# A change to a kernel

A Trainium2 kernel in Tile. Each change is traced through the code before it is run; then its result is given, and at the end why.

## The inputs

From the reference program:

~~~python
D_MODEL = 1024
BATCH = 1
SEQ = 256
DEPTH = 4
CHUNK = 64
N_MIXERS = 3
HEAD_DIM = 64
N_HEADS = D_MODEL // HEAD_DIM
D_FF = -(-8 * D_MODEL // (3 * 256)) * 256
RMS_EPS = 1e-6
ROPE_THETA = 10000.0
RW_DECAY_LORA = max(32, int(round(1.8 * D_MODEL ** 0.5 / 32)) * 32)
RW_AAA_LORA = max(32, int(round(1.8 * D_MODEL ** 0.5 / 32)) * 32)
RW_MV_LORA = max(32, int(round(1.3 * D_MODEL ** 0.5 / 32)) * 32)
RW_GATE_LORA = max(32, int(round(0.6 * D_MODEL ** 0.8 / 32)) * 32)
RW_GN_EPS = HEAD_DIM * 1e-5
SB_QBLOCK = 128
DS_TOPK_MAX = 256
DS_IDX_HEADS = 8
DS_IDX_DIM = 64
DS_QBLOCK = CHUNK
DS_IN_WIDTH = 3 * D_MODEL + DS_IDX_HEADS * DS_IDX_DIM + DS_IDX_DIM + DS_IDX_HEADS
N_RWKV = (DEPTH + 2) // 3
N_SB = (DEPTH + 1) // 3
N_DSA = DEPTH // 3
kernel_name = 'hybrid_rwkv7_stickbreak_dsa'
~~~

The reference program's inputs, by name, type and shape:

~~~text
x: float32 [1, 256, 1024]
norm_mix: float32 [4, 1024]
norm_ffn: float32 [4, 1024]
ffn_w_gu: float32 [4, 1024, 5632]
ffn_w_down: float32 [4, 2816, 1024]
rw_mix: float32 [2, 6, 1024]
rw_w_rkv: float32 [2, 3, 1024, 1024]
rw_w0: float32 [2, 1024]
rw_w1: float32 [2, 1024, 64]
rw_w2: float32 [2, 64, 1024]
rw_a0: float32 [2, 1024]
rw_a1: float32 [2, 1024, 64]
rw_a2: float32 [2, 64, 1024]
rw_g1: float32 [2, 1024, 160]
rw_g2: float32 [2, 160, 1024]
rw_v0: float32 [1, 1024]
rw_v1: float32 [1, 1024, 32]
rw_v2: float32 [1, 32, 1024]
rw_k_k: float32 [2, 1024]
rw_k_a: float32 [2, 1024]
rw_r_k: float32 [2, 16, 64]
rw_ln_w: float32 [2, 1024]
rw_ln_b: float32 [2, 1024]
rw_w_out: float32 [2, 1024, 1024]
sb_w_qkv: float32 [1, 1024, 3072]
sb_w_out: float32 [1, 1024, 1024]
ds_w_in: float32 [1, 1024, 3656]
ds_q_norm: float32 [1, 64]
ds_k_norm: float32 [1, 64]
ds_w_out: float32 [1, 1024, 1024]
~~~

## The kernel

This version passes the check below. Parts that the changes do not touch are left out, as marked.

~~~python
import collections
import heapq
import math
import random
from contextlib import ExitStack
import numpy as np
import concourse.bass as bass
import concourse.tile as tile
from concourse import mybir
from concourse._compat import with_exitstack
F32 = mybir.dt.float32
F32R = mybir.dt.float32r
BF16 = mybir.dt.bfloat16
AF = mybir.ActivationFunctionType
ALU = mybir.AluOpType
AX = mybir.AxisListType
PSUM = bass.MemoryType.PSUM
DRAM = bass.MemoryType.DRAM
P = 128
S = 256
D = 1024
NC = D // P
NF = 11
C = 64
NCH = S // C
HD = 64
NIDX = 8
NSEL = 64
GRAN = 2048
PIECE = 1024
RAWS = 3
TS = 8
XMS = 4
NEG = -1.0e30
TINY_SS = 1e-24
DECAY = -math.exp(-0.5)
VECS = (
# ... lines 38 to 42 left out
VIDX = {n: i for i, n in enumerate(VECS)}
CONSTS = [("ident", 128), ("bones", 128), ("center", 128), ("twice", 128), ("mstrict", 64), ("mincl", 64),
          ("ntri", 128), ("nones", 128), ("msb", 128),
          ("rot", 128), ("dupi", 128), ("dupr", 128), ("cos", 256), ("sin", 256)]
COFF = {}
_o = 0
for _n, _w in CONSTS:
    COFF[_n] = (_o, _w)
    _o += _w
NCONST = _o
CSPLIT = [0, COFF["ntri"][0], COFF["rot"][0], NCONST]
class Region:
    def __init__(self, p0, p1, cols, width):
        self.p0, self.p1 = p0, p1
        cols = np.asarray(cols).ravel()
        self.lo, self.hi = int(cols.min()), int(cols.max()) + 1
        self.mask = None
        if len(cols) < self.hi - self.lo or len(np.unique(cols)) < self.hi - self.lo:
            self.mask = np.zeros(width, bool)
            self.mask[cols] = True
    def meets(self, o):
        if self.p0 >= o.p1 or o.p0 >= self.p1 or self.lo >= o.hi or o.lo >= self.hi:
            return False
        if self.mask is None and o.mask is None:
            return True
        lo, hi = max(self.lo, o.lo), min(self.hi, o.hi)
        a = True if self.mask is None else self.mask[lo:hi]
        b = True if o.mask is None else o.mask[lo:hi]
        return bool(np.any(a & b))
    def covers(self, o):
        return self.mask is None and self.p0 <= o.p0 and self.p1 >= o.p1 and self.lo <= o.lo and self.hi >= o.hi
class Buf:
    def __init__(self, pool, shape, dtype, group, name, kind):
        self.pool, self.shape, self.dtype, self.group, self.name, self.kind = pool, list(shape), dtype, group, name, kind
        self.width = int(np.prod(shape[1:]))
        self.writes, self.reads, self.ops, self.roots = [], [], [], []
        self.real = self.slot = None
    def view(self):
        return View(self, (), 0, self.shape[0], np.arange(self.width).reshape(self.shape[1:]), self.dtype)
    def get(self):
        if self.real is None:
            kw = {} if self.slot is None else {"tag": self.slot, "bufs": 1}
            self.real = self.pool.tile(self.shape, self.dtype, name=self.name, **kw)
        return self.real
class View:
    def __init__(self, buf, steps, p0, p1, cols, dtype):
        self.buf, self.steps, self.p0, self.p1, self.cols, self.dtype = buf, steps, p0, p1, cols, dtype
    def _with(self, step, p0=None, p1=None, cols=None, dtype=None):
        return View(self.buf, self.steps + (step,), self.p0 if p0 is None else p0, self.p1 if p1 is None else p1,
                    self.cols if cols is None else cols, dtype or self.dtype)
    def __getitem__(self, idx):
        if not isinstance(idx, tuple):
            idx = (idx,)
        step = ("get", idx)
        if self.buf.kind == "dram":
            return self._with(step)
        a, b, _ = idx[0].indices(self.p1 - self.p0)
        return self._with(step, self.p0 + a, self.p0 + b, self.cols[idx[1:]])
    def rearrange(self, pattern, **sizes):
        step = ("rearrange", pattern, sizes)
        if self.buf.kind == "dram":
            return self._with(step)
        def parse(text):
            side, group = [], None
            for tok in text.replace("(", " ( ").replace(")", " ) ").split():
                if tok == "(":
                    group = []
                elif tok == ")":
                    side, group = side + [group], None
                elif group is not None:
                    group.append(tok)
                else:
                    side.append([tok])
            return side
        left, right = map(parse, pattern.split("->"))
        dims = []
        for g, n in zip(left[1:], self.cols.shape):
            known = int(np.prod([sizes.get(t, 1) for t in g]))
            dims += [(t, sizes.get(t, n // known if len(g) > 1 else n)) for t in g]
        names = [t for t, _ in dims]
        c = self.cols.reshape([n for _, n in dims])
        c = c.transpose([names.index(t) for g in right[1:] for t in g])
        size = dict(dims)
        return self._with(step, cols=c.reshape([int(np.prod([size[t] for t in g])) for g in right[1:]]))
    def to_broadcast(self, shape):
        return self._with(("to_broadcast", list(shape)), cols=np.broadcast_to(self.cols, shape[1:]))
    def bitcast(self, dtype):
        return self._with(("bitcast", dtype), dtype=dtype)
    def real(self):
        ap = self.buf.get()
        for step, *args in self.steps:
            if step == "get":
                ap = ap[args[0]]
            elif step == "rearrange":
                ap = ap.rearrange(args[0], **args[1])
            else:
                ap = getattr(ap, step)(*args)
        return ap
    def region(self):
        if self.buf.kind != "sbuf":
            return Region(0, 1, [0], 1)
        return Region(self.p0, self.p1, self.cols, self.buf.width)
    @property
    def size(self):
        return int(self.cols.size) if self.buf.kind != "dram" else 0
class Op:
    def __init__(self, eng):
        self.eng, self.instrs, self.cost, self.table, self.cols = eng, [], 0.0, None, 0.0
        self.preds, self.succs, self.alts, self.warmer, self.parts, self.lead = set(), [], {}, False, False, None
        self.end, self.bufs, self.ns, self.lag = 0.0, [], 0.0, 0.0
class Queue:
    def __init__(self, plan, name):
        self.plan, self.name = plan, name
    def __getattr__(self, method):
        return lambda *args, **kw: self.plan.record(self.name, method, args, kw)
TABLES = {AF.Ln: "natural_log_exp_and_others", AF.Exp: "natural_log_exp_and_others", AF.Sigmoid: "sigmoid_and_others",
          AF.Tanh: "sigmoid_and_others", AF.Silu: "silu_and_others"}
ALTS = {("any", "copy"): [("scalar", "copy"), ("vector", "tensor_copy")],
        ("any", "tensor_tensor"): [("vector", "tensor_tensor")],
        ("any", "memset"): [("gpsimd", "memset"), ("vector", "memset")]}
FORMS = {
# ... lines 164 to 171 left out
WINDOW, BUSY = 3413.0, 3300.0
WARMERS = 2
ROW = 3
GAP = 1100.0
RESERVES = (1, 2, 3, 4, 5, 6)
ROUNDS = 16
GAPS = (0.0, 1e3, 2e3, 5e3, 1e4, 3e4, 1e5)
SEEDS, SIGMA = (), 400.0
WAIT = {"tensor": 85.0, "vector": 55.0, "scalar": 40.0, "gpsimd": 40.0, "sync": 0.0}
SPLITS = ('K', 'K')
FREE = ("raw", "xm")
FIRST = ("xb_0", "wh_0", "wh_1", "wh_2", "wl_0", "wl_1", "wl_2", "QC_0", "SZ_0", "PR_0", "s0_0", "s1_0", "SA_0")
LINE = 128
LEAD = {"xb_0": 32, "wh_0": 0, "SZ_0": 32}
BIAS = {"vector": 2.0}
ALPHA, MARGIN = 4.0, 2000.0
SWITCH = 95.0
STICK = 1000.0
FULL, PART, TINY, TRANS = 218.0, 81.0, 30.0, 109.0
LATENCY = {"tensor": 200, "scalar": 130, "vector": 130, "gpsimd": 110, "sync": 2000}
# ... lines 192 to 224 left out
def _columns(method, out, ins):
    w, x = ins[:2]
    if method == "transpose":
        return x.size
    if w.dtype != F32:
        return x.size
    return 4 * x.size * (w.p1 - w.p0) / P * min(1.0, w.size / P) if w.size > 32 else 0.0
class Plan:
    def __init__(self):
        self.ops, self.bufs, self.unit_op, self.groups, self.stage = [], [], None, {}, 0
    def queue(self, name):
        return Queue(self, name)
    def tile(self, pool, shape, dtype, group, name, kind="sbuf"):
        b = Buf(pool, shape, dtype, group, name, kind)
        self.bufs.append(b)
        return b.view()
    def unit(self, at_once=1, ns=0.0):
        plan = self
        class Unit:
            def __enter__(self):
                plan.unit_op = Op("tensor")
                plan.unit_op.ns = ns
            def __exit__(self, *_):
                op, plan.unit_op = plan.unit_op, None
                op.cost /= at_once
                op.cost = op.ns or op.cost
                plan._add(op)
        return Unit()
    def _add(self, op):
        op.preds.discard(op)
        op.idx, op.stage = len(self.ops), self.stage
        self.ops.append(op)
# ... lines 257 to 311 left out
    def after(self, op, preds):
        op.preds |= set(preds)
    def in_turn(self, since, *names):
        ops = [o for o in self.ops[since:] if o.eng == "tensor" and o.instrs[0][1][0].buf.name.startswith(names)]
        for o in ops[1:]:
            o.lead = ops[0]
    def _lead(self):
        for o in self.ops:
            if o.lead is not None:
                o.rank = o.lead.rank - 1e-3 * (o.idx - o.lead.idx)
# ... lines 322 to 333 left out
        load, table, now, before = None, None, [], []
# ... lines 335 to 350 left out
        at = {o: i for i, o in enumerate(order)}
# ... lines 352 to 377 left out
    def _fits(self, order):
        at = {o: i for i, o in enumerate(order)}
        for g, bufs in self.placed.items():
            last = [(-1.0, -1.0)] * self.counts.get(g, 1)
            for b in sorted(bufs, key=lambda b: min(at[o] for o in b.ops)):
                k = min(range(len(last)), key=lambda i: last[i][0])
                if last[k][1] > min(at[o] for o in b.ops):
                    return False
                last[k] = max(o.end for o in b.ops), max(at[o] for o in b.ops)
        return True
# ... lines 388 to 391 left out
        slots = {g: {k: 0.0 for k in range(counts[g])} for g in self.grouped}
# ... lines 393 to 398 left out
        def push(o):
            for e in o.alts or (o.eng,):
                heapq.heappush(pending[e], (o.at, o.idx, o))
# ... lines 402 to 418 left out
        def take(want):
            for b, k in want:
                del slots[b.group][k]
                b.slot = f"{b.group}_{k}"
        def release(o):
            for b in o.bufs:
                b.left -= 1
                b.free_at = max(b.free_at, o.end + LATENCY[o.eng])
                if not b.left:
                    slots[b.group][int(b.slot.rsplit("_", 1)[1])] = b.free_at
                    wake(b.group, b.free_at)
        def wake(g, at):
            again, blocked[g] = blocked[g], []
            for w in again:
                if w.start is None:
                    w.at = max(w.at, at)
                    push(w)
        def filled(t):
            while recent and recent[0][0] <= t - 2 * WINDOW:
                recent.popleft()
            return sum(c * max(0.0, min(1.0, (e - t + WINDOW) / d)) for e, d, c in recent)
        def keep_warm(t):
            nonlocal parts
            w = Op("tensor")
            t, parts = t + (SWITCH if parts else 0.0), False
            w.start, w.idx, w.warmer = t, -1, True
            w.cost = WARMERS * 109.0 * (2 if filled(t) < 0.8 * BUSY else 1)
            out.append(w)
            recent.append((t + w.cost, w.cost, WARMERS * 256.0))
            free["tensor"] = t + w.cost
        def elsewhere(o, e, t, rank):
            here = t + o.alts[e][1] * BIAS.get(e, 1.0)
            for x in o.alts:
                if x != e:
                    busy = sum(q.cost for r, _, q in ready[x] if q.start is None and q is not o and r < rank)
                    if max(free[x], t) + busy + o.alts[x][1] * BIAS.get(x, 1.0) + (60 if x == "gpsimd" else 0) < here:
                        return True
            return False
        def sooner(o, e, t):
            c = o.alts[e][1] if o.alts else o.cost
            for at, _, q in pending[e]:
                if at < t + c and q.start is None and q.rank > o.rank + MARGIN and t + c - at > ALPHA * (at - t):
                    return True
            return False
# ... lines 463 to 506 left out
        done, stalled, force, row = 0, {}, False, 0
# ... lines 508 to 581 left out
    def _run(self, counts, order, seeds=()):
        self._place(counts, order, seeds)
        for reserve in RESERVES:
            r = self._schedule(counts, reserve)
            if r is not None:
                break
        first = self._first() + [r[0]]
        return r, [b - a for a, b in zip(first, first[1:])]
    def _first(self):
        return [0.0] + [min(o.start for o in self.ops if o.stage == k and o.eng == "tensor") for k in range(1, self.stage + 1)]
# ... lines 592 to 636 left out
    def _lat(o, s):
        if o.eng == s.eng:
            return 0.0 if not o.instrs or o.eng in ("tensor", "sync") else 140.0 if o.eng == "scalar" else 125.0
        if o.eng == "sync":
            return 2000.0 + o.lag
        return LATENCY[o.eng]
    def emit(self, nc, counts, warmer):
        def real(a):
            return a.real() if isinstance(a, View) else a
        ops = self.schedule(counts)
        at = 0
        for tag in FIRST:
            b = next(b for b in sorted((b for b in self.bufs if b.slot == tag and b.ops), key=lambda b: min(o.start for o in b.ops)))
            pad = (LEAD.get(tag, at % LINE) - at) % LINE
            if pad:
                b.pool.tile([P, pad // 4], F32, name=f"lead_{tag}")
# ... lines 653 to 663 left out
def trunk(ctx: ExitStack, tc: tile.TileContext, xT_in, vecs_in, wts, lora_in, consts_in, id32_in, outT, order, layers=None):
    nc = tc.nc
    ctx.enter_context(tc.manual_schedule())
    sb = ctx.enter_context(tc.tile_pool(name="sb", bufs=1))
    psum = ctx.enter_context(tc.tile_pool(name="psum", bufs=1, space=PSUM))
    dram = ctx.enter_context(tc.tile_pool(name="dram", bufs=1, space=DRAM))
    plan = Plan()
    pe, dve, act, pool, sp = (plan.queue(n) for n in ("tensor", "vector", "scalar", "gpsimd", "sync"))
    anye = plan.queue("any")
    unit = plan.unit
    def T(shape, group=None, name="t", dtype=F32):
        return plan.tile(sb, [P] + list(shape), dtype, group, name)
    def t1(name):
        return T([S], "t", name)
    def t2(name, dtype=F32):
        return T([2, S], "t2", name, dtype)
    def bank(name, group="ps"):
        return plan.tile(psum, [P, 512], F32, group, name, "psum")
# ... lines 682 to 686 left out
    one = T([P], "t", "one")
# ... lines 688 to 691 left out
    ct = {}
    def load_consts(k, place=None):
        ct[k] = T([CSPLIT[k + 1] - CSPLIT[k]], None, f"consts{k}") if place is None else place
        sp.dma_start(ct[k], consts_in[:, CSPLIT[k]:CSPLIT[k + 1]])
    def consts0():
        load_consts(0)
        pool.tensor_copy(identb, cst("ident"))
        anye.copy(bonesr, cst("bones"))
    def cst(name):
        o, w = COFF[name]
        k = max(i for i in range(3) if CSPLIT[i] <= o)
        return ct[k][:, o - CSPLIT[k]:o - CSPLIT[k] + w]
    def vec(name, c):
        return vt[:, VIDX[name], c:c + 1]
# ... lines 706 to 720 left out
    def f(ap):
        return ap.bitcast(F32)
    def piece(key, raw=None, parts=None):
        i = len(order)
        order.append(key)
        r = T([PIECE], "raw", f"raw{i}") if raw is None else raw
        sp.dma_start(r, wts[i])
        h, l = (T([PIECE], "wh", f"wh{i}", F32R), T([PIECE], "wl", f"wl{i}", F32R)) if parts is None else parts
        anye.copy(h, r)
        dve.tensor_tensor(l, r, f(h), op=ALU.subtract)
        return h, l
    def raw_piece(key):
        i = len(order)
        order.append(key)
        r = T([PIECE], "raw", f"raw{i}")
        sp.dma_start(r, wts[i])
        return r
    def mm3(out, w, x, start, stop):
        (wh, wl), (xh, xl) = w, x
        pe.matmul(out, wh, xh, start=start, stop=False)
        pe.matmul(out, wh, xl, start=False, stop=False)
        pe.matmul(out, wl, xh, start=False, stop=stop)
    def split(h, l, src):
        anye.copy(h, src)
        dve.tensor_tensor(l, src, f(h), op=ALU.subtract)
    def exact(out, w, x, hl):
        split(hl[0], hl[1], x)
        with unit():
            pe.matmul(out, w, hl[0], start=True, stop=False)
            pe.matmul(out, w, hl[1], start=False, stop=True)
    def v3(t, n):
        return t.rearrange("p (k m) -> p k m", k=n)
    def ab(t):
        return t.rearrange("p (a b) -> p a b", a=2)
    def flat(t):
        return t.rearrange("p a b -> p (a b)")
    def add2(t, o, eng=anye):
        eng.copy(t, o[:, S:])
        dve.tensor_tensor(t, o[:, :S], t, op=ALU.add)
    def gemm1(key, x, name, group="g", raw=None, parts=None):
        out = bank(name, group)
        wh, wl = [v3(t, NC) for t in piece(key, raw, parts)]
        for c in range(NC):
            with unit():
                pe.matmul(out, wh[:, c], flat(x[:, c]), start=(c == 0), stop=False)
                pe.matmul(out[:, :S], wl[:, c], x[:, c, 0], start=False, stop=(c == NC - 1))
        return out
    def gemm2(key, xs, name):
        out = bank(name, "g")
        for c in range(NC):
            if c % 4 == 0:
                wh, wl = [v3(t, 4) for t in piece(key + (c // 4,))]
            with unit():
                for i in range(2):
                    sl = slice(i * P, (i + 1) * P)
                    mm3(out[:, i * S:(i + 1) * S], (wh[:, c % 4, sl], wl[:, c % 4, sl]), xs(c),
                        start=(c == 0 and i == 0), stop=(c == NC - 1 and i == 1))
        return out
# ... lines 779 to 822 left out
    def rsqrt_of(ss, w, name, scale, bias):
        m, a, r = t1(name + "m")[:, :w], t1(name + "a")[:, :w], t1(name)[:, :w]
        act.activation(a, ss, AF.Ln, bias=bias, scale=scale)
        log = plan.ops[-1]
        dve.tensor_scalar(m, ss, scale, 1e-6, op0=ALU.mult, op1=ALU.add)
        plan.after(plan.ops[-1], [log])
        act.activation(r, a, AF.Exp, scale=-0.5)
        act.activation(a, r, AF.Square)
        dve.scalar_tensor_tensor(a, a, -0.5, m, op0=ALU.mult, op1=ALU.mult)
        dve.scalar_tensor_tensor(r, a, 1.5, r, op0=ALU.add, op1=ALU.mult)
        return r
    def rstd_bcast(summed=False):
        if summed:
            ss = nstate["ss"]
        else:
            ss, sq = bank("ss"), t1("ssq")
            anye.tensor_tensor(sq, nstate["acc"][:, 0], nstate["acc"][:, 1], op=ALU.add)
            exact(ss[:, :S], onesr, sq, [T([S], "t", "ssr", F32R) for _ in range(2)])
        return rsqrt_of(ss[:, :S], S, "rstd", 1.0 / D, eps_rms)
    def rstd_col(rs):
        r, d = t1("rstdc")[:, :2], t1("rstdd")
        for tb in range(2):
            sl = slice(tb * P, (tb + 1) * P)
            dve.tensor_tensor(d[:, sl], rs[:, sl], cst("ident"), op=ALU.mult)
            act.activation(d[:, sl], d[:, sl], AF.Copy, accum_out=r[:, tb:tb + 1])
        return r
    def xg_of():
        x = nstate["xg"]
        return lambda c: (x[:, c, 0], x[:, c, 1])
    def ffn(layer, after):
        x = nstate["xg"]
        rsb = None
        hs = [v.rearrange("p (i k a s) -> p i k a s", i=n, k=2, a=2)
              for v, n in ((T([4096], g, "h", F32R), 4) for g in ("SA", "SZ", "PR"))]
        ring = T([6, PIECE], "QC", "wring", F32R)
        def place(n):
            return {"parts": (ring[:, n // 2 % 3], ring[:, 3 + n // 2 % 3]) if n % 2 else None}
        for i in range(NF):
# ... lines 861 to 865 left out
            if i == 0:
                rsb = rstd_bcast()[:, None, :].to_broadcast([P, 2, S])
            dve.tensor_tensor(gs, gs, rsb, op=ALU.mult)
            act.activation(gs, gs, AF.Silu)
# ... lines 870 to 875 left out
            h = hs[i // 4][:, i % 4]
            act.copy(h[:, :, 0], us)
            dve.tensor_tensor(h[:, :, 1], us, f(h[:, :, 0]), op=ALU.subtract)
        n, since = 0, len(plan.ops)
        for m in range(NC):
# ... lines 881 to 893 left out
            if m % 2:
                after(m // 2)
    halves = ((0, slice(0, 64), slice(64, 128)), (1, slice(64, 128), slice(0, 64)))
    def c4(ap):
        return ap.rearrange("p (c t) -> p c t", c=NCH)
    def c8(ap):
        return (flat(ap) if len(ap.cols.shape) == 2 else ap).rearrange("p (c t) -> p c t", c=2 * NCH)
    def pairs(t, p):
        t = t[:, p:p + 2]
        return t.rearrange("p n c t -> p (n c) t") if len(t.cols.shape) == 3 else t.rearrange("p n c k t -> p (n c) k t")
    def qc(ap):
        return ap.rearrange("p a b -> p (a b)")
    def rwkv(j, layer, after):
# ... lines 907 to 911 left out
        mu = t1("mu")[:, :4 * NC].rearrange("p (a i c) -> p a i c", a=2, i=2)
        g = vt[:, VIDX[f"nm{layer}"], :][:, None].to_broadcast([P, 2, NC])
        dve.tensor_tensor(mu[:, 1], vt[:, VIDX[f"mw{j}"]:VIDX[f"ma{j}"] + 1, :], g, op=ALU.mult)
        dve.tensor_tensor(mu[:, 0], g, mu[:, 1], op=ALU.subtract)
        w1a1 = [lw[:, o:o + 1024].rearrange("p (c i m) -> p c i m", c=NC, i=2) for o in (0, 4096, 5120)]
        for i in range(2):
            m = mu[:, i].rearrange("p i c -> p c i")[:, :, :, None].to_broadcast([P, NC, 2, 64])
            dve.tensor_tensor(w1a1[1 + i], w1a1[0], m, op=ALU.mult)
        la = bank("lora_in")
# ... lines 921 to 925 left out
        rs = rstd_bcast(True)
        pre, prx = T([4104], "SA", "pre"), T([2, NC, S], "SZ", "prx", F32R)
        h, dh = v3(pre[:, :NC * (S + 1)], NC), v3(pre[:, 2056:2056 + NC * S], NC)
        xr = [prx[:, i] for i in range(2)]
        sk, sk2, sv_ = [n in SPLITS[j] for n in "kKv"]
        kx = T([2, NC, S], "PR", "kx", F32R) if sk or sk2 else None
        xk = None if sk else T([NC, S], "s0" if sk2 or not sv_ else "PR", "xk")
        anye.memset(h[:, :, 0:1], 0.0)
        def mix(t, name, c):
            dve.scalar_tensor_tensor(t, dh[:, c, :], vec(f"{name}{j}", c), h[:, c, 1:], op0=ALU.mult, op1=ALU.add)
        def xm(name, c):
            t = T([S], "xm", "xm")
            mix(t, name, c)
            return t
        def product(key, x, name):
            out = bank(name, "g")
            for c in range(NC):
                if c % 4 == 0:
                    w = v3(raw_piece(key + (c // 4,)), 4)
                with unit():
                    for i in range(2):
                        pe.matmul(out[:, i * S:(i + 1) * S], w[:, c % 4, i * P:(i + 1) * P], x[:, c, :],
                                  start=(c == 0 and i == 0), stop=(c == NC - 1 and i == 1))
            return out
# ... lines 950 to 974 left out
        for b in range(2):
            anye.copy(flat(k_[:, b]), kacc[b])
        for b in range(2, 4):
            if sk or sk2:
                anye.copy(flat(k_[:, b]), gemm2(("rk", j, b), lambda c: (kx[:, 0, c], kx[:, 1, c]), "kp"))
            else:
                anye.copy(flat(k_[:, b]), product(("rk", j, b), xk, "kp"))
        def kps(p):
            return k_[:, p // 2, p % 2, :]
        lar, tl = t2("lar"), T([S], "sqa", "tl")
        dve.tensor_tensor(lar, ab(la), rs[:, None, :].to_broadcast([P, 2, S]), op=ALU.mult)
        dve.tensor_tensor(lar[:, 0, 1:], lar[:, 0, 1:], lar[:, 1, :S - 1], op=ALU.add)
        act.activation(tl[:64], lar[:64, 0], AF.Tanh)
        anye.copy(tl[64:], lar[64:, 0])
        EF = T([2, NC, S], "xb", "EF")
        Et, Ft = EF[:, 0], EF[:, 1]
# ... lines 991 to 1001 left out
        for c in range(NC):
            if c % 2 == 0:
                x = t2("xr")
            mix(x[:, c % 2], "mr", c)
            if c % 2:
                split(xr[0][:, c - 1:c + 1], xr[1][:, c - 1:c + 1], x)
        xv = [T([NC, S], g, "xv", F32R) for g in ("s0", "s1")] if sv_ else T([NC, S], "s1", "xv")
        sg = T([2, S], "sq", "sg")
# ... lines 1010 to 1033 left out
        gv = t1("gv")
        anye.copy(gv[:n], pgb[:n, :S])
        pgb = bank("g1s")
        pe.matmul(pgb[:n, :S], cst("twice")[:n, :n], gv[:n], start=True, stop=True)
        anye.copy(sga, pga[:, :S])
        anye.copy(sgb if j == 1 else sgb[:64], pgb[:, :S] if j == 1 else pgb[:64, :S])
        Dt, dc = T([NC, NCH, C + 1], "s6", "Dt"), T([NC, NCH], "dc", "dc")
        anye.memset(Dt[:, :, :, 0:1], 1.0)
        PR = T([NC, NCH, 2, C], "PR", "PR")
        for p in range(0, NC, 2):
            L = t2("L")
            dve.tensor_tensor_scan(flat(L), flat(chmask), flat(Et[:, p:p + 2]), 0.0, op0=ALU.mult, op1=ALU.add)
            act.activation(pairs(Dt, p)[:, :, 1:], c8(L), AF.Exp, scale=DECAY)
            di = t2("di")
            act.activation(di, L, AF.Exp, scale=-DECAY)
            am = t2("am")
            for q in range(2):
                anye.affine(am[:, q], Ft[:, p + q, :], vec(f"ka{j}", p + q), omka[:, j, p + q:p + q + 1])
            dve.tensor_tensor(Et[:, p:p + 2], am, di, op=ALU.mult)
            dve.tensor_tensor(Ft[:, p:p + 2], Ft[:, p:p + 2], di, op=ALU.mult)
        for n in range(4):
            rp = gemm2(("rr", j, n), lambda c: (xr[0][:, c], xr[1][:, c]), "rp")
            dve.tensor_tensor(pairs(PR, 2 * n)[:, :, 1], c8(rp), pairs(Dt, 2 * n)[:, :, 1:], op=ALU.mult)
        QC = T([NC, NCH, 3, C], "QC", "QC")
        kks = T([NC], "kks", "kks")
        dve.tensor_scalar(kks, vt[:, VIDX[f"kk{j}"], :], 2.0 ** 10, None, op0=ALU.mult)
        for p in range(0, NC, 2):
            sq = t2("ksq")
            for q in range(2):
                act.activation(sq[:, q], kps(p + q), AF.Square, scale=vec(f"kk{j}", p + q))
            ssp = bank("kss")
            pe.matmul(ssp, cst("bones"), flat(sq), start=True, stop=True)
            sd = t2("ksd")
            anye.over(flat(sd), ssp, TINY_SS, lim[:, 0:1])
            act.activation(sd, sd, AF.Ln, bias=lim[:, 1:2], scale=2.0 ** 20)
            act.activation(sd, sd, AF.Exp, scale=-0.5)
            kk = t2("kk")
            for q in range(2):
                dve.scalar_tensor_tensor(kk[:, q], kps(p + q), kks[:, p + q:p + q + 1], sd[:, q], op0=ALU.mult, op1=ALU.mult)
            dve.tensor_tensor(pairs(PR, p)[:, :, 0], c8(kk), pairs(Dt, p)[:, :, :C], op=ALU.mult)
            dve.tensor_tensor(pairs(QC, p)[:, :, ::2], c8(kk)[:, :, None].to_broadcast([P, 2 * NCH, 2, C]),
                              c8(Ft[:, p:p + 2])[:, :, None].to_broadcast([P, 2 * NCH, 2, C]), op=ALU.mult)
            dve.tensor_tensor(pairs(QC, p)[:, :, 1], c8(k_[:, p // 2]), c8(Et[:, p:p + 2]), op=ALU.mult)
        pool.tensor_copy(dc, Dt[:, :, :, C])
        def slots(p, c, hh):
            return qc(QC[halves[hh][1], p, c, hh ^ p % 2:(hh ^ p % 2) + 2, :])
        SB = [T([2, NCH, 4, 2, C], g, "SB") for g in ("SA", "SZ")]
        masks = ct[0][:, COFF["mstrict"][0]:COFF["mstrict"][0] + 2 * C]
        masks = masks.rearrange("p (a t) -> p a t", a=2)[:, None].to_broadcast([P, NCH, 2, C])
        ident = cst("ident")
        for p in range(NC):
            o = bank("sc"), bank("sc")
            with unit(2):
                for c in range(NCH):
                    for hh, r, rb in halves:
                        pe.matmul(o[hh][:, c * P:(c + 1) * P], slots(p, c, hh), qc(PR[r, p, c, :, :]),
                                  start=True, stop=True)
            for hh in range(2):
                dve.tensor_tensor(SB[p // 4][:, hh ^ p % 2, :, p % 4], o[hh].rearrange("p (c a t) -> p c a t", c=NCH, a=2), masks, op=ALU.mult)
        E = T([32, 32], "wh", "E")
        for k in range(2):
            for g in range(4):
                r = slice(g * 32, (g + 1) * 32)
                anye.copy(E[r, :, 16 * k:16 * k + 16], SB[k][r, g // 2, :, :, 0, g % 2 * 32:g % 2 * 32 + 32].rearrange("p c a t -> p t (c a)"))
        inv = T([2, 32, 32], "s7", "inv")
        A, XI = inv[:, 0], inv[:, 1]
        sp.dma_start(XI, id32_in)
        dve.transpose(qc(A), qc(E))
        xtmp = T([S], "xtmp", "xtmp")
        for i in range(31):
            t = xtmp[:, :(i + 1) * (31 - i)].rearrange("p (b a) -> p b a", a=i + 1)
            a = A[:, i + 1:, i:i + 1].to_broadcast([P, 31 - i, i + 1])
            b = XI[:, i:i + 1, :i + 1].to_broadcast([P, 31 - i, i + 1])
            dve.tensor_tensor(t, a, b, op=ALU.mult)
            dve.tensor_tensor(XI[:, i + 1:, :i + 1], XI[:, i + 1:, :i + 1], t, op=ALU.subtract)
        XT = T([32, C], "s0", "XT")
        for r in (slice(32, 64), slice(96, P)):
            anye.memset(XT[r, :, :32], 0.0)
        xd = T([32, 32], "wl", "xd")
        dve.transpose(xd.rearrange("p u i -> p i u"), XI.rearrange("p t i -> p i t"))
        xw = T([32, 32], "wh", "xw")
        dve.transpose(xw.rearrange("p u t -> p t u"), XI)
        for g in (1, 3, 0, 2):
            r = slice(g * 32, (g + 1) * 32)
            anye.copy(XT[r, :, g % 2 * 32:g % 2 * 32 + 32], xw[r])
        pr = T([NC, S], "s6", "pr")
        for p in range(0, NC, 2):
            dve.tensor_tensor(c8(pr[:, p:p + 2]), pairs(PR, p)[:, :, 1], pairs(QC, p)[:, :, 1], op=ALU.mult)
        act.activation(sga, sga, AF.Sigmoid)
        act.activation(sgb[:64], sgb[:64], AF.Sigmoid)
        lg = [T([S], "xm", "lg") for i in range(4)]
        for i in range(4):
            sp.dma_start(lg[i], lora_in[j][:, 4096 + i * S:4096 + (i + 1) * S])
            plan.after(plan.ops[-1], [mixed])
        lg1 = T([2 * S], "sqa", "lg1")
        sp.dma_start(lg1, lora_in[j][:, 5120:5120 + 2 * S])
        def second(out, p, r0, stop):
            r = slice(r0 + (p % 2) * 32, r0 + (p % 2) * 32 + 32)
            pe.matmul(out, lg1[r, (p // 2) * P:(p // 2 + 1) * P], sgb[r], start=(r0 > 0), stop=stop)
        for n in range(4):
            vp = gemm2(("rv", j, n), lambda c: (xv[0][:, c], xv[1][:, c]), "vp") if sv_ else product(("rv", j, n), xv, "vp")
            vps = ab(vp)
            Vn = vfirst[n]
            if j == 0:
                anye.copy(Vn, vps)
                continue
            pv_ = bank("pv"), bank("pv")
# ... lines 1141 to 1146 left out
            dve.tensor_tensor(d_, Vn, vps, op=ALU.subtract)
            dve.tensor_tensor(d_, d_, sv, op=ALU.mult)
            dve.tensor_tensor(Vn, d_, vps, op=ALU.add)
        for p in range(0, NC, 2):
            o = bank("qct"), bank("qct")
            with unit(2, 560.0):
                for q in range(2):
                    for c in range(NCH):
                        for hh, r, rb in halves:
                            pe.transpose(o[hh][:, q * S + c * C:q * S + (c + 1) * C], slots(p + q, c, hh), ident[r, hh * 64:hh * 64 + 64])
            for hh in range(2):
                anye.copy(pairs(QC, p)[:, :, hh], c8(o[hh]))
        UVt = T([2, NC, NCH, C], "xb", "UV")
        UV = [UVt[:, hh] for hh in range(2)]
        BV = QC[:, :, :, 2, :]
        for p in range(0, NC, 2):
            if p % 4 == 0:
                o = bank("vtok"), bank("vtok")
                with unit(1, 990.0):
                    for n in range(2):
                        for c in range(NCH):
                            for q in range(2):
                                for hh, r, rb in halves:
                                    pe.matmul(o[q][r if q else rb, n * S + c * C:n * S + (c + 1) * C],
                                              vfirst[p // 2 + n][r, q, c * C:(c + 1) * C], cst("center")[r, hh * 64:hh * 64 + 64],
                                              start=True, stop=True)
                for q in range(2):
                    for hh, r, rb in halves:
                        anye.copy(UV[hh][rb, p + q:p + q + 3:2], o[q][rb, :].rearrange("p (n c t) -> p n c t", n=2, c=NCH))
            o = bank("bv")
            with unit(1, 980.0):
                for q in range(2):
                    for c in range(NCH):
                        for hh, r, rb in halves:
                            pe.matmul(o[r, q * S + c * C:q * S + (c + 1) * C], SB[p // 4][rb, hh, c, p % 4 + q, 0, :],
                                      UV[hh][rb, p + q, c, :], start=True, stop=True)
            anye.copy(pairs(BV, p), c8(o))
        for p in range(0, NC, 2):
            prs = t2("prs")
            for q in range(2):
                anye.scale(prs[:, q], pr[:, p + q], vec(f"rk{j}", p + q))
            bn = bank("bn")
            exact(bn, bonesr, flat(prs), [flat(t2("prhl", F32R)) for _ in range(2)])
            dve.tensor_tensor(pr[:, p:p + 2], ab(bn), vfirst[p // 2], op=ALU.mult)
        gT = T([NC, S], "s7", "gT")
        for p in range(0, NC, 2):
            pg = bank("pg"), bank("pg")
            with unit():
                for i in range(2):
                    pe.matmul(pg[i][:, :S], lg[p // 2][:, i * P:(i + 1) * P], sga, start=True, stop=False)
                for i in range(2):
                    second(pg[i][:, :S], p + i, 0, True)
            for i in range(2):
                anye.copy(gT[:, p + i, :], pg[i][:, :S])
        def combine(k, c0):
            X, xr_, x = XT[:, 16 * k + 4 * c0:16 * k + 4 * c0 + 8], xw[:, 16 * k + 4 * c0:16 * k + 4 * c0 + 8], xd[:, 16 * k + 4 * c0:16 * k + 4 * c0 + 8]
            z, zs, z2 = bank("cmb1"), t1("zs"), bank("cmb2")
            with unit(1, 540.0):
                for c in range(2 * NCH):
                    for lo in (0, 64):
                        hi = lo + 32
                        pe.matmul(z[hi:hi + 32, c * 32:(c + 1) * 32], SB[k][lo:hi, lo // 64, c0 + c // 4, c % 4, 0, 32:],
                                  x[lo:hi, c], start=True, stop=True)
            for hi in (32, 96):
                anye.copy(zs[hi:hi + 32], z[hi:hi + 32, :S])
            with unit(1, 540.0):
                for c in range(2 * NCH):
                    for lo in (0, 64):
                        hi = lo + 32
                        pe.matmul(z2[lo:hi, c * 32:(c + 1) * 32], zs[hi:hi + 32, c * 32:(c + 1) * 32],
                                  xr_[hi:hi + 32, c], start=True, stop=True)
            for lo in (0, 64):
                anye.scale(X[lo:lo + 32, :, 32:], z2[lo:lo + 32, :S].rearrange("p (c t) -> p c t", c=2 * NCH), -1.0)
        class Chain:
            def __init__(self, p0):
                self.p0, self.Sp = p0, None
                self.Y = [bank("Y", "ps" if p0 >= 4 else "g") for i in range(2)]
            def step(self, c):
                p0, Sp, Y = self.p0, self.Sp, self.Y
                if c == 0:
                    u0 = BV[:, p0:p0 + 4, 0]
                else:
                    a = bank("pS"), bank("pS")
                    u0 = v3(t1("u0"), 4)
                    with unit(1, 290.0):
                        for n in range(2):
                            for q in range(2):
                                for hh, r, rb in halves:
                                    pe.matmul(a[q][rb if q else r, n * C:(n + 1) * C], PR[r, p0 + 2 * n + q, c, 0, :], Sp[r, 2 * n + q, :],
                                              start=True, stop=True)
                    for q in range(2):
                        dve.tensor_tensor(u0[:, q::2], ab(a[q][:, :2 * C]), BV[:, p0 + q:p0 + 4:2, c], op=ALU.add)
                    with unit(1, 514.0):
                        for q in range(4):
                            for hh, r, rb in halves:
                                pe.matmul(Y[q // 2][r, (q % 2) * S + c * C:(q % 2) * S + (c + 1) * C], Sp[r, q, :], PR[r, p0 + q, c, 1, :],
                                          start=False, stop=False)
                a = bank("xu")
                with unit(1, 514.0):
                    for q in range(4):
                        for hh, r, rb in halves:
                            pe.matmul(a[r, q * C:(q + 1) * C], XT[r, 4 * p0 + 4 * c + q, :], u0[r, q, :],
                                      start=True, stop=True)
                for hh, r, rb in halves:
                    anye.scale(UV[hh][r, p0:p0 + 4, c, :], v3(a[r, :4 * C], 4), -1.0)
                if c < NCH - 1:
                    a = bank("qu")
                    Sn = v3(t1("Sn"), 4)
                    with unit(1, 514.0):
                        for q in range(4):
                            for hh, r, rb in halves:
                                pe.matmul(a[rb if q % 2 else r, q * C:(q + 1) * C], QC[:, p0 + q, c, hh ^ q % 2, :], UV[hh][:, p0 + q, c, :],
                                          start=True, stop=True)
                    d = dc[:, p0:p0 + 4, c:c + 1].to_broadcast([P, 4, C])
                    if c == 0:
                        dve.tensor_tensor(Sn, v3(a[:, :4 * C], 4), d, op=ALU.mult)
                    else:
                        dve.tensor_tensor(Sn, v3(a[:, :4 * C], 4), Sp, op=ALU.add)
                        dve.tensor_tensor(Sn, Sn, d, op=ALU.mult)
                    self.Sp = Sn
                with unit(1, 514.0):
                    for q in range(4):
                        for hh, r, rb in halves:
                            pe.matmul(Y[q // 2][rb if q % 2 else r, (q % 2) * S + c * C:(q % 2) * S + (c + 1) * C], UV[hh][:, p0 + q, c, :],
                                      SB[p0 // 4][:, hh, c, q, 1, :], start=(c == 0 and q % 2 == 0),
                                      stop=(c == NCH - 1 and q % 2 == 1))
        def post1(p, Y, yhl):
            sq = t1("ysq")
            act.activation(sq, Y, AF.Square)
            vb = bank("vb")
            pe.matmul(vb[:, :S], cst("bones"), sq, start=True, stop=True)
            sd = t1("ysd")
            act.activation(sd, vb[:, :S], AF.Ln, bias=eps_gn, scale=1.0 / HD)
            act.activation(sd, sd, AF.Exp, scale=-0.5)
            dve.tensor_tensor(sd, Y, sd, op=ALU.mult)
            anye.affine(sd, sd, vec(f"lw{j}", p), vec(f"lb{j}", p))
            anye.tensor_tensor(sd, sd, pr[:, p], op=ALU.add)
            anye.tensor_tensor(sd, sd, gT[:, p], op=ALU.mult)
            split(yhl[:, 0, p % 4, :], yhl[:, 1, p % 4, :], sd)
# ... lines 1286 to 1299 left out
        for k in range(2):
            for c in range(0, NCH, 2):
                combine(k, c)
        for half in range(2):
            ch = Chain(4 * half)
            for c in range(NCH):
                ch.step(c)
            yhl = T([2, 4, S], f"s{1 - half}", "yhl", F32R)
# ... lines 1308 to 1329 left out
    def pv(o, v, vcol, ats):
        with unit(2):
            for tb in range(2):
                for hh in range(2):
                    pe.matmul(o[hh * 64:hh * 64 + 64, tb * P:S], v[:, tb, vcol + hh * 64:vcol + hh * 64 + 64],
                              ats[hh][:, tb * S:S + tb * P], start=(tb == 0), stop=(tb == 1))
    def stick(layer, after):
        xs, x = xg_of(), nstate["xg"]
        sbt, sbu = T([4096], "SA", "sbt"), T([4096], "SZ", "sbu")
        load_consts(1, sbu[:, 3072:3072 + CSPLIT[2] - CSPLIT[1]])
        msb, ntri = T([P], "kc0", "msb", BF16), T([P], "kc1", "ntri", F32R)
        pool.tensor_copy(msb, cst("msb"))
        anye.copy(ntri, cst("ntri"))
        ohl = [T([2, 4, S], f"s{h}", "ohl", F32R) for h in range(2)]
        qk_, es_ = T([8, 2, S], "QC", "qk"), T([5, 2, W3], "PR", "e")
        vt_ = sbu[:, :2048].rearrange("p (a b s) -> p a b s", a=2, b=2)
        ats_ = sbt[:, :8 * W3].rearrange("p (a b h w) -> p a b h w", a=2, b=2, h=2)
# ... lines 1347 to 1390 left out
    def dsa(layer, after):
        xs = xg_of()
        sbt, sbu = T([4096], "SA", "sbt"), T([4096], "SZ", "sbu")
        load_consts(2, sbt[:, 3072:3072 + CSPLIT[3] - CSPLIT[2]])
        cosb = cst("cos")[:, None, :].to_broadcast([P, 2, S])
        sinb = cst("sin")[:, None, :].to_broadcast([P, 2, S])
        cols = (slice(0, P), slice(P, W3))
        ohl = [T([2, 4, S], f"s{h}", "ohl", F32R) for h in range(2)]
        qa_, qk_ = T([8, 2, S], "QC", "qa"), T([8, 2, S], "PR", "qk")
        vt_ = sbu[:, :2048].rearrange("p (a b s) -> p a b s", a=2, b=2)
        prs_ = T([5, W3], "s6", "prs")
# ... lines 1402 to 1404 left out
        rotr = T([P], "kc1", "rotr", F32R)
        anye.copy(rotr, cst("rot"))
        ips = [gemm2(("di", 0), xs, "qi")]
        rs = rstd_bcast()
        rsc = rstd_col(rs)
        rsb = rs[:, None, :].to_broadcast([P, 2, S])
        ips.append(gemm2(("di", 1), xs, "qi"))
        wh, wl = [v3(t, 8) for t in piece(("dk",))]
        o = bank("kiwi")
# ... lines 1414 to 1419 left out
        def flat2(t):
            return [flat(t[:, i]) for i in range(2)]
        def rope(b, a, name, hl):
            ro = bank(name)
            if hl is None:
                pe.matmul(ro, cst("rot"), flat(a), start=True, stop=True)
            else:
                exact(ro, rotr, flat(a), flat2(hl))
            anye.tensor_tensor(b, a, cosb, op=ALU.mult)
            dve.tensor_tensor(a, ab(ro), sinb, op=ALU.mult)
            dve.tensor_tensor(b, b, a, op=ALU.add)
# ... lines 1431 to 1448 left out
        wi = ab(wi)
        sc = w_[:, 0]
        for hI in range(NIDX):
            if hI % 2 == 0:
# ... lines 1453 to 1462 left out
            for tb in range(2):
                if hI == 0:
                    dve.tensor_scalar(sc[:, cols[tb]], re[:, cols[tb]], wi[:, tb, hI:hI + 1], None, op0=ALU.mult)
                else:
                    dve.scalar_tensor_tensor(sc[:, cols[tb]], re[:, cols[tb]], wi[:, tb, hI:hI + 1], sc[:, cols[tb]],
                                             op0=ALU.mult, op1=ALU.add)
        anye.memset(sc[:64, 64:128], -3.0e38)
        anye.memset(sc[:64, P + 192:], -3.0e38)
        m8 = t1("m8")
        for r in range(NSEL // 8):
            for tb in range(2):
                s_, m = sc[:, cols[tb]], m8[:, tb * 8:(tb + 1) * 8]
                dve.max(m, s_)
                dve.match_replace(s_, m, s_, -3.3e38)
# ... lines 1477 to 1530 left out
    def prep_for(s):
        if s is None:
            return lambda j: sp.dma_start(outT[:, 2 * j:2 * j + 2, :], xt[j])
        kind, i = s
        return lambda j: prep_chunk(j, f"nf{i}" if kind == "ffn" else f"nm{i}", kind != "rwkv")
# ... lines 1536 to 1540 left out
        after = prep_for(subs[k + 1] if k + 1 < len(subs) else None)
# ... lines 1542 to 1545 left out
    wx = sb.tile([P, S], BF16, name="warm_x")
    nc.vector.memset(wx, 1.0)
    wo = psum.tile([P, 512], F32, name="warm_o")
    plan.emit(nc, {"ps": 5, "g": 2, "xm": XMS, "raw": RAWS, "wh": 3, "wl": 3, "t": TS, "t2": 5},
              lambda: [nc.tensor.matmul(wo[:, :S], wx[:, :P], wx, start=True, stop=True) for _ in range(WARMERS)])
def _rows(w, r0, nr, c0, n):
    return w[r0:r0 + nr * P, c0:c0 + n].reshape(nr, P, n).transpose(1, 0, 2).reshape(P, nr * n)
def _pad(a, w, rows=P):
    out = np.zeros((rows, w), np.float32)
    out[:a.shape[0], :a.shape[1]] = a
    return out
# ... lines 1557 to 1563 left out
        at = [divmod(b, 2 * NF) for b in range(NC * n, NC * n + NC)]
# ... lines 1565 to 1588 left out
def _subs(layers=None):
    subs = []
    for i in range(4):
        subs.append(("rwkv" if i % 3 == 0 else "stick" if i == 1 else "dsa", i))
        subs.append(("ffn", i))
    return subs if layers is None else [subs[i] for i in layers]
def _npieces(layers=None):
    return sum({"rwkv": 32, "stick": 32, "dsa": 37, "ffn": 66}[k] for k, _ in _subs(layers))
def _lora(d, j):
    w1, w2, a1, a2 = (d[k][j] for k in ("rw_w1", "rw_w2", "rw_a1", "rw_a2"))
    g1, g2, v1, v2 = d["rw_g1"][j], d["rw_g2"][j], d["rw_v1"][0], d["rw_v2"][0]
    last = np.zeros((4, 32, PIECE), np.float32)
    for k, w in enumerate((g2[128:], v2)):
        for i in range(2):
            last[2 * k + i, :, :D // 2] = w.reshape(32, NC, P)[:, i::2].reshape(32, D // 2)
    return np.concatenate([_rows(np.concatenate([w1, a1], 1), 0, 8, 0, 128), np.concatenate([w2, a2], 0),
                           _rows(g1, 0, 8, 0, 128), _rows(np.concatenate([g1[:, 128:], g1[:, 128:], v1, v1], 1), 0, 8, 0, 128),
                           g2[:128], last.reshape(P, PIECE)], 1)
NLORA = 1024 * 6
def _vectors(d):
    def ch(v):
        return np.asarray(v).reshape(NC, P).T
# ... lines 1611 to 1621 left out
    for k, n in (("qn", "ds_q_norm"), ("kn", "ds_k_norm")):
        v[k] = np.repeat(np.tile(d[n][0], 2)[:, None], NC, 1)
# ... lines 1624 to 1652 left out
_ARGS = ("xT", "vecs", "wts", "lora", "consts", "id32")
def _build(nc, layers=None):
    shapes = {"xT": (P, NC, S), "vecs": (P, len(VECS), NC), "wts": (_npieces(layers), P, PIECE), "lora": (2, P, NLORA),
              "consts": (P, NCONST), "id32": (P, 32, 32)}
    args = [nc.dram_tensor(f"in_{n}_dram", shapes[n], F32, kind="ExternalInput").ap() for n in _ARGS]
    args.append(nc.dram_tensor("out_0_dram", (P, NC, S), F32, kind="ExternalOutput").ap())
    order = []
    with tile.TileContext(nc) as tc:
        trunk(tc, *args, order, layers=layers)
    assert len(order) == shapes["wts"][0]
    return order
def _arrays(d, order):
    x = np.asarray(d["x"])[0]
    a = {
        "xT": np.ascontiguousarray(x.T.reshape(NC, P, S).transpose(1, 0, 2)),
        "vecs": _vectors(d),
        "wts": np.stack([_piece(d, k) for k in order]),
        "lora": np.stack([_lora(d, j) for j in range(2)]),
        "consts": _constants(),
        "id32": np.ascontiguousarray(np.broadcast_to(np.eye(32, dtype=np.float32), (P, 32, 32))),
    }
    return {f"in_{n}_dram": a[n] for n in _ARGS}
def kernel(**inputs):
    import concourse.bacc as _bacc
    from concourse.bass_utils import run_bass_kernel_spmd as _run
    d = {k: np.asarray(v) for k, v in inputs.items()}
    nc = _bacc.Bacc("TRN2", target_bir_lowering=False, num_devices=1)
    order = _build(nc)
    r = _run(nc, [_arrays(d, order)], core_ids=[0])
    o = np.asarray(r.results[0]["out_0_dram"])
    return np.ascontiguousarray(o.transpose(1, 0, 2).reshape(D, S).T)[None]
~~~

## The check

Each version is built for the chip and then run in the instruction-level simulator with its race detector on. The run must end, and the outputs must be finite and agree with the reference within bounds. A version can fail by a data race, a semaphore race, a deadlock, NaN or inf, wrong values, a read of memory that it has not written, or a refusal by the build. The simulator fills memory that was never written with NaN and refuses most reads of bytes that still belong to an earlier tile. Tile gives a tile its slot at its first write; tiles of one tag take their slots in the order in which the code first writes them, while other ready work may be reordered; a deadlock over slots is found when the kernel is built.

## Change 1, to the kernel above

~~~diff
--- before.py
+++ after.py
@@ -1051,9 +1051,6 @@
                 anye.affine(am[:, q], Ft[:, p + q, :], vec(f"ka{j}", p + q), omka[:, j, p + q:p + q + 1])
             dve.tensor_tensor(Et[:, p:p + 2], am, di, op=ALU.mult)
             dve.tensor_tensor(Ft[:, p:p + 2], Ft[:, p:p + 2], di, op=ALU.mult)
-        for n in range(4):
-            rp = gemm2(("rr", j, n), lambda c: (xr[0][:, c], xr[1][:, c]), "rp")
-            dve.tensor_tensor(pairs(PR, 2 * n)[:, :, 1], c8(rp), pairs(Dt, 2 * n)[:, :, 1:], op=ALU.mult)
         QC = T([NC, NCH, 3, C], "QC", "QC")
         kks = T([NC], "kks", "kks")
         dve.tensor_scalar(kks, vt[:, VIDX[f"kk{j}"], :], 2.0 ** 10, None, op0=ALU.mult)
@@ -1077,24 +1074,28 @@
         pool.tensor_copy(dc, Dt[:, :, :, C])
         def slots(p, c, hh):
             return qc(QC[halves[hh][1], p, c, hh ^ p % 2:(hh ^ p % 2) + 2, :])
-        SB = [T([2, NCH, 4, 2, C], g, "SB") for g in ("SA", "SZ")]
-        masks = ct[0][:, COFF["mstrict"][0]:COFF["mstrict"][0] + 2 * C]
-        masks = masks.rearrange("p (a t) -> p a t", a=2)[:, None].to_broadcast([P, NCH, 2, C])
+        mask = [ct[0][:, COFF[m][0]:COFF[m][0] + C][:, None, None].to_broadcast([P, NCH, 2, C]) for m in ("mstrict", "mincl")]
         ident = cst("ident")
-        for p in range(NC):
-            o = bank("sc"), bank("sc")
-            with unit(2):
-                for c in range(NCH):
-                    for hh, r, rb in halves:
-                        pe.matmul(o[hh][:, c * P:(c + 1) * P], slots(p, c, hh), qc(PR[r, p, c, :, :]),
-                                  start=True, stop=True)
-            for hh in range(2):
-                dve.tensor_tensor(SB[p // 4][:, hh ^ p % 2, :, p % 4], o[hh].rearrange("p (c a t) -> p c a t", c=NCH, a=2), masks, op=ALU.mult)
+        def scores(a, group):
+            SB = T([2, 2, NCH, 4, C], group, f"SB{a}")
+            for p in (0, 1, 4, 5):
+                o = bank("sc"), bank("sc")
+                with unit(1, 1050.0):
+                    for q in range(2):
+                        for c in range(NCH):
+                            for hh, r, rb in halves:
+                                pe.matmul(o[hh][:, q * S + c * C:q * S + (c + 1) * C], slots(p + 2 * q, c, hh), PR[r, p + 2 * q, c, a, :],
+                                          start=True, stop=True)
+                for hh in range(2):
+                    dve.tensor_tensor(SB[:, p // 4, hh ^ p % 2, :, p % 4::2], o[hh].rearrange("p (q c t) -> p c q t", q=2, c=NCH),
+                                      mask[a], op=ALU.mult)
+            return SB
+        S0 = scores(0, "xb")
         E = T([32, 32], "wh", "E")
         for k in range(2):
             for g in range(4):
                 r = slice(g * 32, (g + 1) * 32)
-                anye.copy(E[r, :, 16 * k:16 * k + 16], SB[k][r, g // 2, :, :, 0, g % 2 * 32:g % 2 * 32 + 32].rearrange("p c a t -> p t (c a)"))
+                anye.copy(E[r, :, 16 * k:16 * k + 16], S0[r, k, g // 2, :, :, g % 2 * 32:g % 2 * 32 + 32].rearrange("p c a t -> p t (c a)"))
         inv = T([2, 32, 32], "s7", "inv")
         A, XI = inv[:, 0], inv[:, 1]
         sp.dma_start(XI, id32_in)
@@ -1116,6 +1117,10 @@
         for g in (1, 3, 0, 2):
             r = slice(g * 32, (g + 1) * 32)
             anye.copy(XT[r, :, g % 2 * 32:g % 2 * 32 + 32], xw[r])
+        for n in range(4):
+            rp = gemm2(("rr", j, n), lambda c: (xr[0][:, c], xr[1][:, c]), "rp")
+            dve.tensor_tensor(pairs(PR, 2 * n)[:, :, 1], c8(rp), pairs(Dt, 2 * n)[:, :, 1:], op=ALU.mult)
+        S1 = scores(1, "SZ")
         pr = T([NC, S], "s6", "pr")
         for p in range(0, NC, 2):
             dve.tensor_tensor(c8(pr[:, p:p + 2]), pairs(PR, p)[:, :, 1], pairs(QC, p)[:, :, 1], op=ALU.mult)
@@ -1156,7 +1161,7 @@
                             pe.transpose(o[hh][:, q * S + c * C:q * S + (c + 1) * C], slots(p + q, c, hh), ident[r, hh * 64:hh * 64 + 64])
             for hh in range(2):
                 anye.copy(pairs(QC, p)[:, :, hh], c8(o[hh]))
-        UVt = T([2, NC, NCH, C], "xb", "UV")
+        UVt = T([2, NC, NCH, C], "SA", "UV")
         UV = [UVt[:, hh] for hh in range(2)]
         BV = QC[:, :, :, 2, :]
         for p in range(0, NC, 2):
@@ -1178,7 +1183,7 @@
                 for q in range(2):
                     for c in range(NCH):
                         for hh, r, rb in halves:
-                            pe.matmul(o[r, q * S + c * C:q * S + (c + 1) * C], SB[p // 4][rb, hh, c, p % 4 + q, 0, :],
+                            pe.matmul(o[r, q * S + c * C:q * S + (c + 1) * C], S0[rb, p // 4, hh, c, p % 4 + q, :],
                                       UV[hh][rb, p + q, c, :], start=True, stop=True)
             anye.copy(pairs(BV, p), c8(o))
         for p in range(0, NC, 2):
@@ -1205,7 +1210,7 @@
                 for c in range(2 * NCH):
                     for lo in (0, 64):
                         hi = lo + 32
-                        pe.matmul(z[hi:hi + 32, c * 32:(c + 1) * 32], SB[k][lo:hi, lo // 64, c0 + c // 4, c % 4, 0, 32:],
+                        pe.matmul(z[hi:hi + 32, c * 32:(c + 1) * 32], S0[lo:hi, k, lo // 64, c0 + c // 4, c % 4, 32:],
                                   x[lo:hi, c], start=True, stop=True)
             for hi in (32, 96):
                 anye.copy(zs[hi:hi + 32], z[hi:hi + 32, :S])
@@ -1268,7 +1273,7 @@
                     for q in range(4):
                         for hh, r, rb in halves:
                             pe.matmul(Y[q // 2][rb if q % 2 else r, (q % 2) * S + c * C:(q % 2) * S + (c + 1) * C], UV[hh][:, p0 + q, c, :],
-                                      SB[p0 // 4][:, hh, c, q, 1, :], start=(c == 0 and q % 2 == 0),
+                                      S1[:, p0 // 4, hh, c, q, :], start=(c == 0 and q % 2 == 0),
                                       stop=(c == NCH - 1 and q % 2 == 1))
         def post1(p, Y, yhl):
             sq = t1("ysq")
~~~

### Trace

1. Hunks in order.
- Hunk 1 removes the `rr` gemm2 loop, which writes `PR[..., 1, :]` and reads `xr` (tile `prx`, group SZ) and `Dt` (group s6).
- Hunk 2 replaces `SB` (two tiles, SA and SZ) by `scores(a, group)`, adds `mask[0..1]` and `S0` in group xb. "sc" banks now hold `q * S + c * C` columns, and `E` reads `S0`.
- Hunk 3 puts the `rr` loop after the `XT` copies and adds `S1` in group SZ.
- Hunk 4 moves `UVt` from xb to SA.
- Hunks 5 and 6 make the `bv` and `cmb1` matmuls read `S0`.
- Hunk 7 makes the `Y` matmul read `S1`.

2. Shapes. `S0` is [P, 2, 2, 4, 4, 64], 4096 fp32 or 16 KiB a partition. `EF` and the old `UVt` in xb are also 4096 elements. `prx` in SZ is 4096, and `pre` in SA is 4104, so `UVt` fits there. No slot grows. In each matmul `slots()` is [64, 128], the moving operand `PR[r, p + 2q, c, a, :]` is [64, 64], and the output is [128, 64]. The last output (q=1, c=3) covers columns 448..511, inside one bank. All three operands sit in legal memories, and both inputs start at the partition of `r`.

3. Indices. For p=0 the pairs are 0 and 2, the destination is k=0 and `0::2` selects a=0,2. For p=1: pairs 1,3 and a=1,3. For p=4: pairs 4,6, k=1, a=0,2. For p=5: pairs 5,7, k=1, a=1,3. So pair n lands at k=n//4, a=n%4, as in the old `SB[p // 4][..., p % 4]`. The parity `hh ^ p % 2` equals the parity inside `slots(p + 2q, ...)`, since 2q is even. With hh=0,1 both halves are written, so all 4096 elements are filled. The destination is [P, 4, 2, 64], the source `p c q t` is [P, 4, 2, 64], and the mask broadcasts to the same shape. `mstrict` goes with a=0 and `mincl` with a=1, which is the old adjacent layout in `CONSTS`.

4. Readers. `S0[r, k, g // 2, :, :, 32 columns]` keeps dims (c, a, t); steps are 256 and 64 with 4 values of a, so `(c a)` merges. `S0[rb, p // 4, hh, c, p % 4 + q, :]`, `S0[lo:hi, k, lo // 64, c0 + c // 4, c % 4, 32:]` and `S1[:, p0 // 4, hh, c, q, :]` map one to one onto the old `SB` indices.

5. PSUM banks. Do the two row tiles write one bank at once? hh=0 (rows 0..63) writes `o[0]` and hh=1 (rows 64..127) writes `o[1]`. The Trainium skill, "PSUM — Partial Sum Buffer", forbids different row tiles on one bank at the same time; separate tiles avoid that. Every matmul has `start=True, stop=True` on its own columns; the same page says the first flag clears bits and leaves data, so earlier columns survive. The DVE op has one PSUM input only.

6. Writers before readers. `scores(0)` reads `PR[..., 0, :]` and `QC`, both written in the `kk` loop above it. `scores(1)` reads `PR[..., 1, :]`, written by the moved loop just before, and reads `QC` before the in-place `anye.copy(pairs(QC, p)[:, :, hh], ...)` in code order. `pr` reads `PR[..., 1]` after the loop. The removed block carried no hand-written waits; the dependency tracking (`record`, `_access`) is left out.

7. Slots. Groups not in the counts dictionary have one slot (`self.counts.get(g, 1)`), and that slot passes on only when all ops of its tile are done. The question for each group is whether the holder's last reader needs the next tile.
- xb: `EF` ends at the `QC` writes, which precede `S0`. `S0` ends at `combine`, which needs `XT`, `xw`, `xd`; none needs xb.
- SZ: `prx` is read by the `rr` gemm, and `S1` depends on that gemm through `PR`. The order is natural.
- SA: `pre` holds `h`, `dh`; `UVt` follows the `rv` product, which consumes `xv`, mixed from `pre`. Where `xv` is filled is left out, but it precedes `rv`.
- s6: `Dt` is last read in the moved loop, and `pr` depends on it.

8. wh and wl, three slots each. The moved loop takes 4 × 2 = 8 pieces, each with one `wh` and one `wl` tile. In code order `E` (wh) is finished at `dve.transpose(qc(A), qc(E))`. `xw` (wh) and `xd` (wl) now come before the pieces and live until `combine`. That leaves two slots in each group for the pieces, and a gemm2 needs only one piece at a time (c=0..3 the first, c=4..7 the second). Does `xw` wait on `combine` while a piece waits on `xw`? Two free slots rotate, so no. `SPLITS = ('K', 'K')` gives `sv_` false, so `rv` uses `raw_piece` only. In the emitted order the plan gives each tile a fixed tag such as `wh_1` with `bufs=1`, chosen along its own schedule, so tag order follows the emitted order.

9. Could the plan's greedy slot taking lock? A piece is taken early by `anye.copy(h, r)`. If three `rr` pieces hold wh, their gemm needs `xr` and a "g" bank, neither dependent on `E`. Among the users of the "g" banks (2) are `rp`, `vp` and, for half 0, `Y`. `rp` is released by a DVE op needing `PR` and `Dt`, already live. `vp` is released by the write to `vfirst`, which for j=1 needs `lg1` (sqa, after `tl`) and "ps" banks. `Y` is first written at c=0 by the matmul reading `S1`, so it is taken after all `rp` banks. The "ps" banks (5): `scores(1)` takes two and its evacuation needs SZ, free only after the last `rr` matmul. Units for p=0,1 could hold 4 banks while `rr` n=2,3 runs; those need "g", wh, wl and raw only, so they finish. `vtok` banks can wait for SA, which is free once `pre` is done. `_schedule` also retries over `RESERVES`; `_place`, `choose` and `room` are left out.

10. Does `FIRST` still find its tags? `xb_0`, `SZ_0`, `SA_0`, `wh_0..2` all keep tiles. The argument `ns=1050.0` only feeds the cost model.

11. Unwritten bytes in `UVt`. The V half `UV[hh][rb]` comes from the `vtok` copies, and the U half `UV[hh][r, ..., c]` from `anye.scale` before the full-partition reads at chunk c. The move to SA changes neither write, so nothing of `pre` is read under the new name.

12. Weighing. Values, shapes, banks and space match the old version, and no slot cycle follows from the printed lines. The riskiest access is the write of `S1` into SZ over `prx`; it is closed by `scores(1)` depending on the moved `pairs(PR, 2 * n)[:, :, 1]` writes and by the one slot of SZ, which `S1` gets only after the last `xr` read. The residual risk is a slot stall in the unseen scheduler. The forecast is a pass.

Verdict before the run: it passes the check (chance of passing: 82 in 100).

### Result

The version passed the check.

## Why change 1 passed

A near version failed with a data race:

~~~text
PsumBankConflict: PSUM bank conflict (core 0): PE WRITE(sc_693) and the earlier PE WRITE(sc_693) both use PSUM bank 2, partitions 0-31, and nothing orders them: the earlier instruction is PE instruction #325 and engine PE is only synchronized with PE instructions through #271. PSUM collision: two Tensor Engine matmuls from different row tiles (stationary operands at SBUF partitions 64 and 0, tiling mode 64x128) write the same PSUM bank quadrant (partitions 0-127 and 0-127) without ordering. The PE array runs different row tiles of one tiling mode concurrently; on trn2 this is NRT error 1004 (PSUM_COLLISION) at 4 or more fp32 columns per matmul and silently wrong sums at 1-2 columns.
[cut]
~~~

From that version to this one:

~~~diff
--- before.py
+++ after.py
@@ -1079,5 +1079,5 @@
         def scores(a, group):
             SB = T([2, 2, NCH, 4, C], group, f"SB{a}")
-            for p in range(0, NC, 2):
+            for p in (0, 1, 4, 5):
                 o = bank("sc"), bank("sc")
                 with unit(1, 1050.0):
@@ -1085,11 +1085,11 @@
                         for c in range(NCH):
                             for hh, r, rb in halves:
-                                pe.matmul(o[hh ^ q][:, q * S + c * C:q * S + (c + 1) * C], slots(p + q, c, hh), PR[r, p + q, c, a, :],
+                                pe.matmul(o[hh][:, q * S + c * C:q * S + (c + 1) * C], slots(p + 2 * q, c, hh), PR[r, p + 2 * q, c, a, :],
                                           start=True, stop=True)
                 for hh in range(2):
-                    dve.tensor_tensor(SB[:, p // 4, hh, :, p % 4:p % 4 + 2], o[hh].rearrange("p (q c t) -> p c q t", q=2, c=NCH),
+                    dve.tensor_tensor(SB[:, p // 4, hh ^ p % 2, :, p % 4::2], o[hh].rearrange("p (q c t) -> p c q t", q=2, c=NCH),
                                       mask[a], op=ALU.mult)
             return SB
-        S0 = scores(0, "SA")
+        S0 = scores(0, "xb")
         E = T([32, 32], "wh", "E")
         for k in range(2):
@@ -1162,5 +1162,5 @@
             for hh in range(2):
                 anye.copy(pairs(QC, p)[:, :, hh], c8(o[hh]))
-        UVt = T([2, NC, NCH, C], "xb", "UV")
+        UVt = T([2, NC, NCH, C], "SA", "UV")
         UV = [UVt[:, hh] for hh in range(2)]
         BV = QC[:, :, :, 2, :]
~~~

The most fragile place is the bank index in `scores`. `slots(p, c, hh)` and `PR[r, ...]` start at partition 0 for hh=0 and at 64 for hh=1, so they are two row tiles. Each output spans all 128 partitions.

The rule is in the Trainium skill, "PSUM — Partial Sum Buffer": TensorE writes from different row tiles must not reach one bank and quadrant together. The message agrees with the page, giving error 1004 at 4 or more fp32 columns, and these matmuls write 64.

`o[hh][:, q * S + c * C:...]` keeps each "sc" bank to one row tile, as `o[hh]` did before the change. The loop `for p in (0, 1, 4, 5)` with `p + 2 * q` makes this possible with one evacuation per bank. Both pairs of a unit share parity, so the swap goes into the destination index `hh ^ p % 2`.

The near version paired `p + q` and put the swap in the bank, `o[hh ^ q]`. Each bank took one row tile at q=0 and the other at q=1. The message reports two PE writes to `sc_693` in bank 2, with stationary operands at partitions 64 and 0. The pair is likely q=0, c=3, hh=1 followed directly by q=1, c=0, hh=0, both into `o[1]`. A chip run of either version: not run.

The trace in hindsight. The forecast was right. Step 5 decided it, tying each row tile to its own bank, with step 3 confirming the parity. One detail is false: step 9 says that `_schedule` retries over `RESERVES`, but in the printed code `_run` loops over `RESERVES` and calls `_schedule` with each value until one call returns a result.

Step 12 ranked the SZ write as riskiest, while the near run failed at the bank index. Steps 6 to 9 rested on left-out lines (`record`, `_access`, `_place`, `choose`, `room`, the filling of `xv`, the `pv_` matmuls).

The pass shows that the built schedule has no slot stall.

To carry over. When matmuls with operands at partitions 0 and 64 are repacked into shared PSUM banks, list for every loop index which row tile writes which bank and quadrant, and check that no unordered pair from different row tiles of one tiling mode meets. Where a parity swap in the bank index would bring different row tiles of one tiling mode into one bank and quadrant and nothing orders them, it belongs elsewhere, as here in the evacuation's destination index.
